# A change to a kernel

A Trainium2 kernel in Tile. Each change is traced through the code before it is run; then its result is given, and at the end why.

## The inputs

From the reference program:

~~~python
D_MODEL = 1024
BATCH = 1
SEQ = 512
DEPTH = 2
GRID_W = 64
N_META = 16
HEAD_DIM = 64
ATTN_HEADS = 8
ATTN_KV_HEADS = 2
ATTN_GROUP = ATTN_HEADS // ATTN_KV_HEADS
ATTN_WIDTH = ATTN_HEADS * HEAD_DIM
ATTN_KV_WIDTH = ATTN_KV_HEADS * HEAD_DIM
NA_HEADS = 8
NA_WIDTH = NA_HEADS * HEAD_DIM
NA_KH_MAX = 8
NA_KW = 16
Q_BLOCK = 128
ROPE_THETA = 10000.0
EPS = 1e-6
IN_SPLITS = (ATTN_WIDTH, ATTN_KV_WIDTH, ATTN_KV_WIDTH, ATTN_WIDTH,
             NA_WIDTH, NA_WIDTH, NA_WIDTH, NA_WIDTH, D_MODEL, D_MODEL)
IN_COLS = ATTN_WIDTH * 2 + ATTN_KV_WIDTH * 2 + NA_WIDTH * 4 + D_MODEL * 2
kernel_name = "hybrid_gqa_natten_gated_encoder"
_drawn_inputs = setup_inputs
def setup_inputs(seed: int = 0) -> dict:
    key = jax.random.key(seed)
    ks = jax.random.split(key, 12)
    f32 = jnp.float32
    x = jax.random.normal(ks[0], (BATCH, SEQ, D_MODEL), f32)
    meta_tokens = jax.random.normal(ks[1], (N_META, D_MODEL), f32)
    norm_g = 1.0 + 0.05 * jax.random.normal(ks[2], (DEPTH, D_MODEL), f32)
    w_in = jax.random.normal(ks[3], (DEPTH, D_MODEL, IN_COLS), f32) * D_MODEL ** -0.5
    q_norm_g = 1.0 + 0.05 * jax.random.normal(ks[4], (DEPTH, HEAD_DIM), f32)
    k_norm_g = 1.0 + 0.05 * jax.random.normal(ks[5], (DEPTH, HEAD_DIM), f32)
    na_rpb = 0.1 * jax.random.normal(ks[6], (DEPTH, NA_HEADS, 2 * NA_KH_MAX - 1, 2 * NA_KW - 1), f32)
    w_o_attn = jax.random.normal(ks[7], (DEPTH, ATTN_WIDTH, D_MODEL), f32) * ATTN_WIDTH ** -0.5
    w_o_na = jax.random.normal(ks[8], (DEPTH, NA_WIDTH, D_MODEL), f32) * NA_WIDTH ** -0.5
    w_out = jax.random.normal(ks[9], (DEPTH, D_MODEL, D_MODEL), f32) * D_MODEL ** -0.5
    final_norm_g = 1.0 + 0.05 * jax.random.normal(ks[10], (D_MODEL,), f32)
    return {"x": x, "meta_tokens": meta_tokens, "norm_g": norm_g, "w_in": w_in,
            "q_norm_g": q_norm_g, "k_norm_g": k_norm_g, "na_rpb": na_rpb,
            "w_o_attn": w_o_attn, "w_o_na": w_o_na, "w_out": w_out,
            "final_norm_g": final_norm_g}
def setup_inputs(seed=0):
    import zlib
    import numpy as np
    out = dict(_drawn_inputs(seed))
    spreads = {}
    factors = {'norm_g': 7.448, 'q_norm_g': 8.0, 'k_norm_g': 8.0, 'na_rpb': 8.0}
    for name, (base, spread) in spreads.items():
        noise = np.random.default_rng([zlib.crc32(name.encode()), seed]).standard_normal(out[name].shape)
        drawn = base * np.exp(spread * noise) if base else spread * noise
        out[name] = __import__('jax').numpy.asarray(drawn.astype(out[name].dtype))
    for name, factor in factors.items():
        out[name] = (out[name] * factor).astype(out[name].dtype)
    return out
~~~

## The kernel

This version passes the check below. Parts that the changes do not touch are left out, as marked.

~~~python
from collections import deque
from contextlib import ExitStack
import numpy as np
import concourse.bass as bass
import concourse.tile as tile
from concourse import mybir
from concourse.masks import make_identity
from concourse._compat import with_exitstack
F32 = mybir.dt.float32
F32R = mybir.dt.float32r
I32 = mybir.dt.int32
AF = mybir.ActivationFunctionType
ALU = mybir.AluOpType
AX = mybir.AxisListType
P = 128
D = 1024
KT = 8
GW, GH = 64, 8
NREAL = GW * GH
NMETA = 16
NTOK = NREAL + NMETA
HALF = NTOK // 2
NKEY = NTOK + 2 * NMETA
LAST = NTOK - P
HD = 64
EPS = 1e-6
NEG = -1e30
DEPTH = 2
GQA_AT = ({"scores": (0, 2), "transposes": (3, 4), "meta": 5, "sums": (5, 7)},
# ... lines 30 to 37 stand in the diff
NCHUNK = 58
LAG = 3
BLK = ((0, 0, 208), (208, 64, 272), (480, 208, 272), (752, 352, 208))
BLK_META = (176, 112, 112, 176)
def _window_index():
    key = list(range(192)) + [-1] * 16 + list(range(192, 320)) + [-1] * 16 + list(range(320, 512)) + [-1] * 16
    idx = np.empty((P, 960), np.int64)
    for b, (base, k0, n) in enumerate(BLK):
        for i in range(n):
            kt = key[k0 + i]
            for p in range(P):
                q = P * b + p
                c, r = q // GH, q % GH
                if kt < 0:
                    v = 466
                else:
                    kc, kr = kt // GH, kt % GH
# ... lines 55 to 58 left out
def _rope_tables():
    p = np.arange(NREAL)
    row = np.concatenate([(p % GH), np.zeros(NMETA)]).astype(np.float32)
    col = np.concatenate([(p // GH), np.zeros(NMETA)]).astype(np.float32)
# ... lines 63 to 65 left out
    cos, sin = np.cos(ang).T, np.sin(ang).T
# ... lines 67 to 70 left out
def trunk_kernel(ctx: ExitStack, tc: tile.TileContext, xT, w, gn, gf, bias, rope, out):
# ... lines 72 to 74 left out
    slots = ctx.enter_context(tc.tile_pool(name="slots", bufs=1))
    tiny = ctx.enter_context(tc.tile_pool(name="tiny", bufs=2))
# ... lines 77 to 79 left out
    ps_t = ctx.enter_context(tc.tile_pool(name="ps_t", bufs=2, space=PS))
    ps_a = ctx.enter_context(tc.tile_pool(name="ps_a", bufs=1, space=PS))
    BUFS = {"h": 16, "M": 16, "O": 8, "K": 4, "T": 2, "R": 2, "B": 9, "E": 6, "G": 8, "KB": 4, "KR": 2, "raw": 3, "whi": 4, "wlo": 4}
    def slot(tag, name, dt=F32):
        return slots.tile([P, NKEY if tag in ("KB", "KR") else NTOK], dt, tag=tag, bufs=BUFS[tag], name=name)
    def bank(pool, name, tag):
        return pool.tile([P, 512], F32, tag=tag, name=name)
    def transposed(ps, src, n=P):
# ... lines 88 to 92 left out
        for _ in range(10):
# ... lines 94 to 112 left out
    g_in = [gains[:, KT * l:KT * (l + 1)] for l in range(DEPTH)]
    g_q = [gains[:, 24 + l:25 + l] for l in range(DEPTH)]
    g_k = [gains[:, 26 + l:27 + l] for l in range(DEPTH)]
    padded = {}
    for kind, (cols, n, dt) in {"ga": (256, 1, F32R), "na": (512, 1, F32R), "mm": (NMETA, 1, F32R), "pm": (32, 1, F32)}.items():
        padded[kind] = deque(cpool.tile([P, cols], dt, name=f"{kind}{i}") for i in range(n))
        for t in padded[kind]:
            nc.gpsimd.memset(t.bitcast(F32) if dt is F32R else t, 0.0)
    def pad_tile(kind):
        padded[kind].rotate(1)
        return padded[kind][0]
    x1d = dpool.tile([NREAL, D], F32, name="x1d")
    def rows(hh):
        return slice(HD * hh, HD * hh + HD), slice(HD - HD * hh, P - HD * hh)
    split_at = {}
    def split(hi, lo, src):
        with tc.high_priority():
            split_at["hi"] = nc.scalar.copy(hi, src)
            split_at["any"] = nc.vector.tensor_sub(lo, src, hi.bitcast(F32))
    def newton(out, x, tmp):
        nc.vector.scalar_tensor_tensor(tmp, out, -0.5, out, op0=ALU.mult, op1=ALU.mult)
        nc.vector.tensor_mul(tmp, tmp, x)
        return nc.vector.scalar_tensor_tensor(out, tmp, 1.5, out, op0=ALU.add, op1=ALU.mult)
# ... lines 136 to 142 stand in the diff
        for j in range(4):
            cols += [KB + j, QB + j, VB + j, ZB + j, ZA + j]
        order += [(l, c, i) for c in cols for i in range(2)]
        if l == 0:
            order = order[1:2] + order[3:]
        for gate, wo in ((GB, WOB), (GA, WOA)):
# ... lines 149 to 156 stand in the diff
        with ExitStack() as held:
            if "load" in split_at:
                held.enter_context(tc.issue_after(split_at["load"].ins))
# ... lines 160 to 189 stand in the diff
            self.phases, self.now, self.todo, self.due, self.every = phases, 0, deque(), {}, None
        def tick(self):
            self.now += 1
            if self.every:
                self.every()
            for part in self.due.pop(self.now, ()):
                part()
            if self.todo and self.now % 4 == self.phases[l] and self.todo[0][0]():
                for after, part in self.todo.popleft()[1]():
                    if after == 0:
                        part()
                    else:
                        self.due.setdefault(self.now + after, []).append(part)
        def later(self, after, part):
            self.due.setdefault(self.now + after, []).append(part)
# ... lines 205 to 207 left out
    side_na, side_gqa = Side(NA_AT_TICK), Side(GQA_AT_TICK)
    def tick():
        side_na.tick()
        side_gqa.tick()
    def product(l, c, rhs, full, halves=(0, 1), name="pp", spans=None):
        ws = [weights(l, c, i) for i in halves]
        n = 4 * len(ws)
        for a, b in spans or (((0, HALF), (HALF, NTOK)) if full else ((0, NREAL),)):
            ps = bank(ps_p, f"{name}{l}_{c}_{a}", "pp")[:, :b - a]
            for i in range(n):
                wh, wl = (t[:, P * (i % 4):P * (i % 4 + 1)] for t in ws[i // 4])
                rh, rl = rhs[i]
                nc.tensor.matmul(ps, wh, rh[:, a:b], start=i == 0, stop=False)
                nc.tensor.matmul(ps, wh, rl[:, a:b], start=False, stop=False)
                nc.tensor.matmul(ps, wl, rh[:, a:b], start=False, stop=i == n - 1)
                if not full and i == 3 and n == 8:
                    tick()
            with tc.high_priority():
                yield ps, a, b
            tick()
    h_last = {}
    def normed(l, k, x, n):
        hi, lo = slot("h", f"hh{l}_{k}", F32R), slot("h", f"hl{l}_{k}", F32R)
        h_last["hi"] = nc.scalar.mul(hi[:, :n], x, g_in[l][:, k:k + 1])
# ... lines 232 to 240 stand in the diff
        return ss
    def token_tiles(n):
        return [P * t for t in range(4)] + ([LAST] if n > NREAL else [])
    def split_squares(ss, n, name, tag="G"):
        sh, sl = slot(tag, f"ssh{name}", F32R), slot(tag, f"ssl{name}", F32R)
        split(sh[:, :n], sl[:, :n], ss[:, :n])
        return sh, sl
    def inverse_rms(ss, n, name):
        tt = token_tiles(n)
        k = len(tt)
        sh, sl = ss
        ps = bank(ps_t, f"ms{name}", "tp")
        for t, a in enumerate(tt):
            for i, v in enumerate((sh, sl)):
# ... lines 255 to 263 stand in the diff
            for ins in done:
                if ins is not None:
                    held.enter_context(tc.issue_after(ins))
            part()
    def piece(c, i):
        raw = slot("K", f"rawp{c}_{i}")[:, :2 * P]
        hi, lo = (slot("O", f"w{'hl'[v]}p{c}_{i}", F32R)[:, :2 * P] for v in range(2))
        nc.sync.dma_start(raw, w[0, c][:, 2 * P * i:2 * P * (i + 1)])
        done[0] = nc.scalar.copy(hi, raw).ins
        done[1] = nc.gpsimd.tensor_sub(lo, raw, hi.bitcast(F32)).ins
        pieces[c, i] = hi, lo
    def half(c):
        weights(0, c, 1, 1)
        done[:] = split_at["weights"]
    def feature(k):
        xs.append(slot("M", f"x0_{k}"))
        nc.sync.dma_start(xs[k], xT[k])
        h.append(normed(0, k, xs[k], NTOK))
        done[0] = h_last["hi"].ins
    for part in ((piece, QA, 0), (feature, 0), (piece, QA + 1, 0), (feature, 1), (piece, QA, 1), (piece, QA + 1, 1),
# ... lines 284 to 298 stand in the diff
        first[c] = [(ps[i] if c == QA else ps[:, i, :HALF], a, b) for i, (a, b) in enumerate(ends)]
    for c, k in sorted(((c, k) for c in first for k in range(KT)), key=lambda x: (x[1] + 2 * (x[0] > QA and x[1] > 3), x[0])):
        wh, wl = (t[:, P * (k % 4):P * (k % 4 + 1)] for t in weights(0, c, k // 4, 1)) if k > 3 else (
            t[:, P * (k % 2):P * (k % 2 + 1)] for t in pieces[c, k // 2])
        for wt, rt in ((wh, 0), (wh, 1), (wl, 0)):
            for ps, a, b in first[c]:
                nc.tensor.matmul(ps, wt, h[k][rt][:, a:b], start=k == 0 and wt is wh and rt == 0,
                                 stop=k == KT - 1 and wt is wl)
    for l in range(DEPTH):
        last = l == DEPTH - 1
        full = not last
        N = NTOK if full else NREAL
        def project(c, full=full, l=l):
            return first[c] if l == 0 and c in first else product(l, c, h, full)
        cos, sin = slot("B", f"cos{l}"), slot("B", f"sin{l}")
        nc.sync.dma_start(cos, rope[0])
        nc.sync.dma_start(sin, rope[1])
        mps = ps_s.tile([P, 2, 512], F32, tag="S", name=f"mh{l}")
        def sum_squares(j, n, qh, ql):
            for i, (a, b) in enumerate(((0, HALF), (HALF, n))):
                for v in (qh, ql):
                    nc.tensor.matmul(mps[:10, i, :b - a], sel_h[j], v[:, a:b], start=j == 0 and v is qh,
# ... lines 321 to 340 stand in the diff
            hi = slot(tag, name, F32R)
            nc.scalar.copy(hi[:, :n], x[:, :n])
            lo = x.bitcast(F32R)
            eng.tensor_sub(lo[:, :n], x[:, :n], hi[:, :n].bitcast(F32))
            return hi, lo
        def move(dst, d, src, s, n):
            nc.sync.dma_start(dst[d, :n].bitcast(F32), src[s, :n].bitcast(F32))
        def stack_q(tag, name, q, n, eng):
            hi, lo = halves_of(tag, name + "b", q, n, eng)
            first = slot(tag, name + "a", F32R)
            move(first, up, hi, up, n)
            move(first, down, lo, up, n)
            move(hi, up, lo, down, n)
            return first, hi
        def stack_k(tag, name, k, n, eng):
            both = []
            for i, t in enumerate(halves_of(tag, name + "h0", k, n, eng)):
                pair = [slot(tag, f"{name}{'hl'[i]}{hh}", F32R) if hh or i else t for hh in range(2)]
                for hh in (1, 0):
                    for to in (up, down):
                        if pair[hh] is not t or to is down:
                            move(pair[hh], to, t, (up, down)[hh], n)
                both.append(pair)
            return list(zip(*both))
        def stack_soon(tag, name, k, n):
            pairs = []
            for hh, r in enumerate((up, down)):
                kh, kl = slot(tag, f"{name}h{hh}", F32R), slot(tag, f"{name}l{hh}", F32R)
                for to in (up, down):
                    if hh and to is up:
                        continue
                    nc.scalar.copy(kh[to, :n], k[r, :n])
                    nc.vector.tensor_sub(kl[to, :n], k[r, :n], kh[to, :n].bitcast(F32))
                    if hh:
                        move(kh, up, kh, down, n)
                        move(kl, up, kl, down, n)
                pairs.append((kh, kl))
            return pairs
        def score(ps, q, k, qs, ks):
            nc.tensor.matmul(ps, q[:, qs], k[0][:, ks], start=True, stop=False)
            nc.tensor.matmul(ps, q[:, qs], k[1][:, ks], start=False, stop=True)
        rbc = slot("R", f"rbc{l}")
        st = {}
# ... lines 384 to 390 stand in the diff
                nc.tensor.transpose(ps[:, P * t:P * (t + 1)], st["rx"][:, t:t + 1].to_broadcast([P, P]), ident)
            nc.scalar.copy(rbc[:, :NREAL], ps)
            ps = bank(ps_t, f"rbm{l}", "tp")
# ... lines 394 to 417 stand in the diff
            nc.vector.tensor_copy(f, st["r3"][:, t, c].rearrange("p t (n h) -> p (t n) h", h=2).unsqueeze(3)
                                  .to_broadcast([P, n, 2, HD]))
            return f.rearrange("p n h d -> p n (h d)")
        def head_means():
            st["msb"] = slot("G", f"msb{l}")
            nc.scalar.copy(st["msb"][:10].rearrange("p (i t) -> p i t", i=2), mps[:10, :, :HALF])
        def head_roots():
            ps = bank(ps_a, f"mt{l}", "avn")
            for t, a in enumerate(token_tiles(NTOK)):
                nc.tensor.transpose(ps[:, 10 * t:10 * t + 10], st["msb"][:10, a:a + P], ident[:10, :10])
            mh = tiny.tile([P, 50], F32, tag="mh", bufs=1, name=f"mh{l}")
            rh = tiny.tile([P, 50], F32, tag="rh", bufs=1, name=f"rh{l}")
            m3, st["r3"] = (t.rearrange("p (t c) -> p t c", t=5) for t in (mh, rh))
            p3 = ps[:, :50].rearrange("p (t c) -> p t c", t=5)
            e3 = st["mx"].unsqueeze(2).to_broadcast([P, 5, 10])
            nc.vector.scalar_tensor_tensor(m3, e3, EPS, p3, op0=ALU.mult, op1=ALU.add)
            rsqrt(st["r3"][:, :, 8:10], m3[:, :, 8:10])
            r, x = (t[:, :, 0:8] for t in (st["r3"], m3))
            tm = tiny.tile([P, 5, 8], F32, tag="tmh", bufs=1, name=f"tmh{l}")
            nc.vector.tensor_scalar(r.bitcast(I32), x.bitcast(I32), -0.5, float(0x5f3759df), op0=ALU.mult, op1=ALU.add)
            with tc.issue_after(newton(r, x, tm).ins):
                st["fk"] = pair_factors(slice(0, 4), slice(8, 10), 4, "k")
                st["fm"] = pair_factors(slice(4, 5), slice(8, 10), 1, "km")
            for _ in range(2):
                newton(r, x, tm)
            st["r8"] = tiny.tile([P, 4, 8], F32, tag="r8", name=f"r8_{l}")
            nc.vector.tensor_scalar_mul(st["r8"], r[:, 0:4], 0.125)
        def keys_scaled():
            ps = bank(ps_t, f"rk{l}", "tp")
            for t in range(4):
                nc.tensor.transpose(ps[:, P * t:P * (t + 1)], st["fk"][:, t], ident)
            nc.vector.tensor_mul(k[:, :NREAL], k[:, :NREAL], ps)
            ps = bank(ps_t, f"rkm{l}", "tp")
            nc.tensor.transpose(ps[:, :P], st["fm"][:, 0], ident)
            nc.vector.tensor_mul(k[:, NREAL:], k[:, NREAL:], ps[:, P - NMETA:P])
            KA2.extend(stack_soon("K", f"KA{l}", k, NTOK))
        def meta_queries():
            ps = bank(ps_t, f"rqm{l}", "tp")
            qm = tiny.tile([P, 4, NMETA], F32, tag="qm", bufs=1, name=f"qm{l}")
# ... lines 457 to 459 left out
            nc.vector.tensor_mul(qm, qmeta, ps.rearrange("p (j t) -> p j t", j=4)[:, :, P - NMETA:])
            t = tiny.tile([P, 2, 2, 32], F32R, tag="Q2m", bufs=1, name=f"Q2m{l}")
            for hh in range(2):
                r, o = rows(hh)
                src = qm[r].rearrange("p (v j) t -> p v (j t)", v=2)
                nc.vector.tensor_copy(t[r, :, hh], src)
                nc.vector.tensor_sub(t[o, :, hh], src, t[r, :, hh].bitcast(F32))
            Q2m.extend(t[:, v].rearrange("p h t -> p (h t)") for v in range(2))
        KA2, Q2m, started = [], [], []
        for after, part in zip(NORM_AT[l]["heads"], (head_means, head_roots, keys_scaled, meta_queries,
                                                  lambda: started.append(1))):
            if full or part is not meta_queries:
                side_gqa.later(after, part)
# ... lines 473 to 479 stand in the diff
            ps = bank(ps_t, f"vt{name}", "tp")
            for i, (u, a, _) in enumerate(tiles):
                nc.tensor.transpose(ps[:n, P * i:P * (i + 1)], v[:, a:a + n], ident)
            u, e = tiles[0][0], len(tiles)
            src = ps[:n, :P * e].rearrange("p (t h d) -> p t h d", t=e, h=2)
            split(out[:n, u:u + e, :, 0], out[:n, u:u + e, :, 1], src)
            if n == 32:
                for p in (slice(0, 16), slice(64, P)):
                    nc.gpsimd.memset(out[p, u].rearrange("p h s d -> p (h s d)").bitcast(F32), 0.0)
# ... lines 489 to 494 stand in the diff
        def silu_gate(tag, c, name):
            t, th = slot(tag, name), slot(tag, name + "t")
            for ps, a, b in project(c):
                nc.vector.scalar_tensor_tensor(t[:, a:b], ps, 0.5, rbc[:, a:b], op0=ALU.mult, op1=ALU.mult)
                nc.scalar.activation(th[:, a:b], t[:, a:b], AF.Tanh)
            nc.vector.scalar_tensor_tensor(t[:, :N], th[:, :N], 1.0, t[:, :N], op0=ALU.add, op1=ALU.mult)
            return t
        def combine(tag, o, hh, av, c0, n):
            r, q = rows(hh)
            t = slot(tag, f"cmb{nc.next_id()}")
            nc.scalar.copy(t[r, :n], av[q, :n])
            nc.vector.tensor_add(o[r, c0:c0 + n], av[r, :n], t[r, :n])
        def gated(tag, o, gate, name):
            hi, lo = slot(tag, name + "h", F32R), slot(tag, name + "l", F32R)
            nc.vector.tensor_mul(o[:, :N], o[:, :N], gate[:, :N])
            split(hi[:, :N], lo[:, :N], o[:, :N])
            return hi, lo
        def rows2(v):
            return v.rearrange("p s d -> p (s d)")
        def split_down(t, tp, rows, a, b):
            with tc.high_priority():
                nc.scalar.copy(t[:rows, a:b], tp)
                nc.vector.tensor_sub(t[rows:2 * rows, a:b], tp, t[:rows, a:b].bitcast(F32))
        zgate, oa, o_t = {}, [None] * 4, {}
        def softmax(q, qs, kv, n, scale, name):
            S = ps_s.tile([P, 2, 512], F32, tag="S", name=f"S{name}")
            for i in range(2):
                score(S[:n, i, :HALF], q, KA2[kv], qs, slice(HALF * i, HALF * (i + 1)))
            st = tiny.tile([P, 4], F32, tag="st", bufs=6, name=f"st{name}")
            p = slot("M", f"P{name}")
            with tc.high_priority():
                nc.vector.tensor_reduce(st[:n, 0:1], S[:n, :, :HALF], axis=AX.XY, op=ALU.max, negate=True)
                nc.vector.tensor_scalar_mul(st[:n, 1:2], st[:n, 0:1], scale)
                nc.scalar.activation(p[:n].rearrange("p (i k) -> p i k", i=2), S[:n, :, :HALF], AF.Exp,
                                     bias=st[:n, 1:2], scale=scale, accum_out=st[:n, 2:3])
# ... lines 530 to 532 left out
        def global_unit(kv, parts, n, name, done):
# ... lines 534 to 536 left out
            def scores(i):
                q, qs, scale = parts[i]
                c["p"].append(softmax(q, qs, kv, n, scale, f"{name}_{i}"))
            def transposes(kt):
                tp = bank(ps_t, f"pt{name}_{kt}", "tp")
                for i in range(per):
                    for t, p in enumerate(c["p"]):
                        o = width * i + n * t
                        transposed(tp[:, o:o + n], p[:n, P * (kt + i):P * (kt + i + 1)], n)
                th, tl = slot("G", f"pth{name}_{kt}", F32R), slot("G", f"ptl{name}_{kt}", F32R)
                split(th[:, :width * per], tl[:, :width * per], tp[:, :width * per])
                for i in range(per):
                    for v in (th, tl):
                        c["t"].append((VA2[:, kt + i, kv], v[:, width * i:width * (i + 1)]))
            def meta_transposes():
                tp = bank(ps_t, f"ptm{name}", "tp")
                for t, p in enumerate(c["p"]):
                    transposed(tp[:32, n * t:n * t + n], p[:n, NTOK - 32:NTOK], n)
                tm = pad_tile("ga")
                split_down(tm, tp[:32, :width], 32, 0, width)
                c["t"].append((VA2[:, 4, kv], tm[:, :width]))
            def sums(first, last):
                if first == 0:
                    c["av"] = bank(ps_a, f"av{name}", "avg")[:, :width]
                for i in range(first, last):
                    nc.tensor.matmul(c["av"], rows2(c["t"][i][0]), c["t"][i][1], start=i == 0, stop=i == 8)
                if last == 9:
                    done(c["av"])
            steps = [(at, lambda i=i: scores(i)) for i, at in zip(range(len(parts)), GQA_AT[l]["scores"])]
            n_t = 4 // per
            for i, (at, then) in enumerate(zip(GQA_AT[l]["transposes"][:n_t], GQA_AT[l]["sums"][-n_t:])):
                steps.append((at, lambda kt=per * i: transposes(kt)))
                f = 2 * per * (i + 1)
                steps.append((then, lambda a=2 * per * i, b=f + (f == 8): sums(a, b)))
# ... lines 571 to 580 stand in the diff
                o_t[j] = slot("T", f"oa{l}_{j}")
            combine("G", o_t[j], hh, av, 256 * i, 256)
            if hh == 1 and i == 1:
                oa[j] = gated("O", o_t[j], zgate[j], f"oa{l}_{j}")
        def start_meta(kv):
            for j in (2 * kv, 2 * kv + 1):
                if j not in o_t:
                    o_t[j] = slot("T", f"oa{l}_{j}")
            return global_unit(kv, [(Q2m[kv], slice(0, 64), 0.125)], 64, f"m{l}_{kv}", lambda av: meta_done(kv, av))
        def start_unit(hd, i):
            parts = [(Q2[hd], slice(P * t, P * (t + 1)), st["r8"][:, t, hd:hd + 1]) for t in (2 * i, 2 * i + 1)]
            return global_unit(hd // 4, parts, P, f"{l}_{hd}_{i}", lambda av: unit_done(hd, i, av))
        for hd in range(8):
            if full and hd % 4 == 1:
                side_gqa.todo.append((lambda started=started: started, lambda kv=hd // 4: start_meta(kv)))
            for i in range(2):
                ok = (lambda started=started: started) if (hd % 2, i) != (1, 1) else (lambda j=hd // 2: j in zgate)
                side_gqa.todo.append((ok, lambda hd=hd, i=i: start_unit(hd, i)))
        ob, kvq, zb = [None] * 4, {}, {}
        def windowed_head(hd):
            j, hh, nm = hd // 2, hd % 2, f"{l}_{hd}"
            c = {}
            def prepare():
                c["bias"] = slots.tile([P, 960], F32, tag="bias", bufs=2, name=f"bias{nm}")
                nc.sync.dma_start(c["bias"], bias[l, hd])
                c["k"], c["q"] = kvq[j]["k2"][hh], kvq[j]["q2"][hh]
            def scores():
                S = ps_s.tile([P, 2, 512], F32, tag="S", name=f"Sb{nm}")
                st = tiny.tile([P, 3, 4], F32, tag="stb", bufs=3, name=f"stb{nm}")
# ... lines 610 to 613 left out
                for b, (base, k0, n) in enumerate(BLK):
                    i, c0 = b // 2, base - 480 * (b // 2)
                    score(S[:, i, c0:c0 + n], c["q"], c["k"], slice(P * b, P * (b + 1)), slice(k0, k0 + n))
                for b, (base, k0, n) in enumerate(BLK):
                    i, c0 = b // 2, base - 480 * (b // 2)
                    with tc.high_priority():
                        nc.vector.tensor_tensor_reduce(pb[b], S[:, i, c0:c0 + n], c["bias"][:, base:base + n], -1.0, 3e38,
                                                       ALU.add, ALU.min, st[:, 0, b:b + 1])
# ... lines 622 to 669 left out
            def sums():
                VB2, o = kvq[j]["v2"], kvq[j]["o"]
                av = bank(ps_a, f"avb{nm}", "avn")
# ... lines 673 to 681 left out
                if full:
                    av = bank(ps_t, f"avbm{nm}", "tp")
# ... lines 684 to 738 left out
        def merge_half(m, t, c, br, out, spans=None):
            for ps, a, b in product(l, c + m // 2, br, full, (m % 2,), f"y{m % 2}", spans):
# ... lines 741 to 743 left out
        for m in range(8 + LAG):
            if m < 8:
                gates[m] = merge_gate(GB, m)
            if m == LAG - 1:
                side_na.finish()
            if m >= LAG:
                mb.append(slot("B", f"mb{l}_{m - LAG}"))
                for _ in merge_half(m - LAG, gates[m - LAG], WOB, ob, mb[m - LAG]):
                    pass
        mixed = []
        for m in range(8 + LAG):
            if m < 8:
                gates[m] = merge_gate(GA, m)
            if m == LAG - 1:
                side_gqa.finish()
            if m >= LAG:
                ma = slot("G", f"ma{l}_{m - LAG}")
                hi, lo = slot("M", f"mxh{l}_{m}", F32R), slot("M", f"mxl{l}_{m}", F32R)
                end = m == 7 + LAG
                for a, b in merge_half(m - LAG, gates[m - LAG], WOA, oa, ma):
                    if (end and full) or b == N:
                        a = a if end else 0
# ... lines 766 to 773 stand in the diff
        for m in range(8):
            while len(xr) < min(8, m + 3):
                xr.append(slot("G", f"xr{l}_{len(xr)}"))
                nc.sync.dma_start(xr[-1], xT[len(xr) - 1])
            x = xr[m]
            for ps, a, b in product(l, WOUT + m, mixed, full):
                nc.vector.scalar_tensor_tensor(x[:, a:b], ps, 0.5, x[:, a:b], op0=ALU.mult, op1=ALU.add)
            xt = slot("O", f"xt{m}")[:, :NREAL]
            nc.vector.transpose(xt, x[:, :NREAL])
            for i in range(4):
                side_gqa.later(28 + 2 * m + i, lambda m=m, a=32 * i, xt=xt: nc.sync.dma_start(
                    x1d.rearrange("(b i) f -> i b f", i=32)[:, :, P * m + a:P * m + a + 32],
# ... lines 786 to 793 stand in the diff
        for t in range(4):
            xs[f, t] = slot("G", f"xf{f}_{t}")[:, :D // 2]
            in_turn(xs[f, t], x1d[P * t:P * (t + 1), cols])
        gb.append(slot("E", f"gb{f}")[:, :D // 2])
# ... lines 798 to 804 stand in the diff
        for t in range(4):
# ... lines 806 to 812 stand in the diff
                nc.tensor.matmul(ps, ml, wh, start=False, stop=kt == KT - 1)
            end = f == 1 and t == 3
            with tc.high_priority():
                for i, (a, b) in enumerate(((0, D // 4), (D // 4, D // 2)) if end else ((0, D // 2),)):
                    nc.vector.scalar_tensor_tensor(x[:, a:b], ps[:, a:b], 0.5, x[:, a:b], op0=ALU.mult, op1=ALU.add)
                    sq = slot("B", f"sqf{f}_{t}_{i}")
                    nc.scalar.activation(sq[:, a:b], x[:, a:b], AF.Square, accum_out=acc[:, t, f + i:f + i + 1])
                    nc.vector.tensor_scalar(ms[:, t:t + 1], acc[:, t, f + i:f + i + 1], 1.0 / D, ms[:, t:t + 1] if f else EPS,
# ... lines 821 to 823 left out
            else:
                rsqrt(rx[:, t:t + 1], ms[:, t:t + 1])
                with tc.high_priority():
                    nc.scalar.mul(xs[0, t], xs[0, t], rx[:, t:t + 1])
                    nc.scalar.dma_start(out[P * t:P * (t + 1), :D // 2], xs[0, t])
                    nc.vector.scalar_tensor_tensor(x, x, rx[:, t:t + 1], gb[1], op0=ALU.mult, op1=ALU.mult)
                    nc.sync.dma_start(out[P * t:P * (t + 1), D // 2:], x)
    side_gqa.finish()
def kernel(x, meta_tokens, norm_g, w_in, q_norm_g, k_norm_g, na_rpb, w_o_attn, w_o_na, w_out, final_norm_g):
# ... lines 833 to 836 left out
    x, meta_tokens, norm_g, w_in, q_norm_g, k_norm_g, na_rpb, w_o_attn, w_o_na, w_out, final_norm_g = (
        np.asarray(a) for a in (x, meta_tokens, norm_g, w_in, q_norm_g, k_norm_g, na_rpb, w_o_attn, w_o_na,
                                w_out, final_norm_g))
    xr = x[0].reshape(GH, GW, D).transpose(2, 1, 0).reshape(D, NREAL)
    xT = np.concatenate([xr, meta_tokens.T], axis=1).reshape(KT, P, NTOK)
    wi = w_in.reshape(DEPTH, KT, P, 42, P).transpose(0, 3, 2, 1, 4)
    wa = w_o_attn.reshape(DEPTH, 4, P, 4, 2, P).transpose(0, 3, 2, 4, 1, 5).reshape(DEPTH, 4, P, KT, P)
# ... lines 844 to 849 stand in the diff
        + [np.concatenate([k_norm_g[l]] * 2)[:, None] for l in range(DEPTH)], axis=1)
    tab = np.concatenate([na_rpb.reshape(DEPTH, 8, 15 * 31),
                          np.broadcast_to(np.array([NEG, 0.0], np.float32), (DEPTH, 8, 2))], axis=2)
    bias = tab[:, :, _window_index()]
    rope = np.stack(_rope_tables())
    gf = np.broadcast_to(final_norm_g, (P, D))
    ins = {"xT": xT, "w": w, "gains": gains, "gf": gf, "bias": bias, "rope": rope}
    nc = _bacc.Bacc("TRN2", target_bir_lowering=False, num_devices=1)
    arrays, aps = {}, {}
    for name, a in ins.items():
        a = np.ascontiguousarray(a)
        arrays[f"in_{name}_dram"] = a
        aps[name] = nc.dram_tensor(f"in_{name}_dram", a.shape, _mybir.dt.from_np(a.dtype), kind="ExternalInput").ap()
    out = nc.dram_tensor("out_0_dram", (NREAL, D), _mybir.dt.float32, kind="ExternalOutput").ap()
    with _tile.TileContext(nc) as tc:
        trunk_kernel(tc, aps["xT"], aps["w"], aps["gains"], aps["gf"], aps["bias"], aps["rope"], out)
    r = _run(nc, [arrays], core_ids=[0])
    got = r.results[0]["out_0_dram"].reshape(GW, GH, D).transpose(1, 0, 2).reshape(1, NREAL, D)
    return np.ascontiguousarray(got)
~~~

## The check

Each version is built for the chip and then run in the instruction-level simulator with its race detector on. The run must end, and the outputs must be finite and agree with the reference within bounds. A version can fail by a data race, a semaphore race, a deadlock, NaN or inf, wrong values, a read of memory that it has not written, or a refusal by the build. The simulator fills memory that was never written with NaN and refuses most reads of bytes that still belong to an earlier tile. Tile gives a tile its slot at its first write; tiles of one tag take their slots in the order in which the code first writes them, while other ready work may be reordered; a deadlock over slots is found when the kernel is built. The race detector takes semaphore waits and drains, with what follows from them, as order. Queue order serves between TensorE's matmuls and transposes, except in the row-tile case below; on another engine it does not order a compute instruction's write after an earlier compute instruction's read, whatever the distance. It also counts as data races, when nothing orders them, two engines on one PSUM bank and 32-partition quadrant, reads included; two matmuls from different row tiles of one tiling mode into one bank and quadrant; and two Pool instructions in which different Q7 cores both read or both write the same 16 partitions, the cores being counted from each operand's start partition. A wait on an engine's compute instruction covers its earlier compute instructions. Most reads of SBUF or PSUM bytes last written under another tensor's name are refused, padding included.

## Change 1, to the kernel above

~~~diff
--- before.py
+++ after.py
@@ -30,8 +30,8 @@
           {"scores": (0, 1), "transposes": (3, 6), "meta": 6, "sums": (5, 7)})
 NA_AT = ({"stages": (0, 2, 5, 5, 5, 7), "values": (3, 4, 6)},
          {"stages": (0, 2, 4, 5, 5, 7), "values": (3, 4, 5)})
-NORM_AT = ({"tokens": (1, 4, 6), "squares": (2, 2, 2, 3, 2), "heads": (2, 3, 5, 8, 6), "values": (1, 3)},
-           {"tokens": (1, 3, 5), "squares": (2, 2, 2, 3, 2), "heads": (2, 3, 5, 8, 6), "values": (1, 3)})
+NORM_AT = ({"tokens": (1, 4, 6), "squares": (2, 2, 2, 3, 2), "heads": (2, 3, 5, 7, 6), "values": (1, 4)},
+           {"tokens": (1, 3, 5), "squares": (2, 2, 2, 3, 2), "heads": (2, 3, 5, 7, 6), "values": (1, 4)})
 GQA_AT_TICK, NA_AT_TICK = (0, 0), (1, 1)
 QA, KA, VA, ZA, QB, KB, VB, ZB, GA, GB = 0, 4, 5, 6, 10, 14, 18, 22, 26, 34
 WOA, WOB, WOUT = 42, 46, 50
@@ -136,7 +136,7 @@
     def rsqrt(out, x):
         with tc.high_priority():
             e = minus_half.unsqueeze(2) if len(x.shape) == 3 else minus_half
-            nc.gpsimd.tensor_tensor(out, x, e.to_broadcast(list(x.shape)), op=ALU.pow)
+            return nc.gpsimd.tensor_tensor(out, x, e.to_broadcast(list(x.shape)), op=ALU.pow)
     order = []
     for l in range(DEPTH):
         cols = [QA, QA + 1, QA + 2, QA + 3, KA, VA]
@@ -149,8 +149,7 @@
             for m in range(8 + LAG):
                 order += [(l, gate + m, 0), (l, gate + m, 1)] if m < 8 else []
                 order += [(l, wo + (m - LAG) // 2, (m - LAG) % 2)] if m >= LAG else []
-        order += [(l, WOUT + m, i) for m in range(8) for i in range(2)]
-    KEEP = ["K"] * 4 + ["KB"] * 3 + ["T"] * 2 + ["O"] * 7
+        order += [(l, WOUT + m, i) for m in range(8) for i in range(2)] if l < DEPTH - 1 else []
     place = {key: i for i, key in enumerate(order)}
     ready = []
     def in_turn(dst, src):
@@ -160,30 +159,32 @@
             split_at["load"] = nc.sync.dma_start(dst, src)
     def weights(l, c, half, ahead=3):
         for l_, c_, i in order[len(ready):place[l, c, half] + ahead]:
-            name, u = f"{l_}_{c_}_{i}", 2 * (c_ - WOUT) + i
-            kept = l_ == DEPTH - 1 and c_ >= WOUT
-            tag = ("raw", "raw", "raw", "whi", "wlo", "whi", "wlo")[u % 7] if kept else "raw"
-            raw = slots.tile([P, 4 * P], F32, tag=tag, bufs=BUFS[tag], name="raw" + name)
-            if kept:
-                c0, kt = WOUT + 4 * (u // KT), u % KT
-                in_turn(raw.rearrange("p (c n) -> p c n", c=4),
-                        w[l_, c0:c0 + 4, :, P * kt:P * (kt + 1)].rearrange("c p n -> p c n"))
-            else:
-                nc.sync.dma_start(raw, w[l_, c_][:, 4 * P * i:4 * P * (i + 1)])
-            hi, lo = (slots.tile([P, 4 * P], F32R, tag="whi", bufs=BUFS["whi"], name="whi" + name),
-                      slots.tile([P, 4 * P], F32R, tag="wlo", bufs=BUFS["wlo"], name="wlo" + name)) if not kept else (
-                slot(tag, name + tag, F32R)[:, :4 * P] for tag in ("h", KEEP[u]))
+            name = f"{l_}_{c_}_{i}"
+            raw = slots.tile([P, 4 * P], F32, tag="raw", bufs=BUFS["raw"], name="raw" + name)
+            nc.sync.dma_start(raw, w[l_, c_][:, 4 * P * i:4 * P * (i + 1)])
+            hi, lo = (slots.tile([P, 4 * P], F32R, tag=tag, bufs=BUFS[tag], name=tag + name) for tag in ("whi", "wlo"))
             cast = nc.scalar.copy(hi, raw)
-            eng = nc.vector if kept and u in (3, 5, 7) else nc.gpsimd
-            sub = eng.tensor_sub(lo, raw, hi.bitcast(F32))
-            if kept and u > 2:
-                tc.add_manual_dep(sub.ins, split_at["any"].ins.name,
-                                  mybir.DependencyInfo(mybir.DependencyClass.Sync, mybir.DependencyReason.DATA))
+            sub = nc.gpsimd.tensor_sub(lo, raw, hi.bitcast(F32))
             split_at["weights"] = cast.ins, sub.ins
-            if eng is nc.gpsimd:
-                split_at["pool"] = sub.ins
             ready.append((hi, lo))
         return ready[place[l, c, half]]
+    LOAD = ["KR", "KR", "bias", "bias", "KB", "T", "T", "raw"]
+    KEEP = ["K"] * 4 + ["KB"] * 3 + ["R"] + ["O"] * 8
+    last_raw, last_w = {}, {}
+    def last_load(us):
+        for u in us:
+            tag = LOAD[u % KT]
+            t = slots.tile([P, 960 if tag == "bias" else 4 * P], F32, tag=tag, bufs=2 if tag == "bias" else BUFS[tag],
+                           name=f"rawl{u}") if tag in ("raw", "bias") else slot(tag, f"rawl{u}")
+            last_raw[u] = t[:, :4 * P]
+            in_turn(last_raw[u], w[DEPTH - 1, WOUT + u % KT][:, 4 * P * (u // KT):4 * P * (u // KT + 1)])
+    def last_split(us):
+        for u in us:
+            hi, lo = (slot(tag, f"wl{u}{tag}", F32R)[:, :4 * P] for tag in ("h", KEEP[u]))
+            cast = nc.scalar.copy(hi, last_raw[u])
+            sub = nc.gpsimd.tensor_sub(lo, last_raw[u], hi.bitcast(F32))
+            split_at["weights"] = cast.ins, sub.ins
+            last_w[u] = hi, lo
     l = 0
     class Side:
         def __init__(self, phases):
@@ -232,9 +233,12 @@
         h_last["lo"] = nc.vector.scalar_tensor_tensor(lo[:, :n], x, g_in[l][:, k:k + 1], hi[:, :n].bitcast(F32),
                                                       op0=ALU.mult, op1=ALU.subtract)
         return hi, lo
+    def squared(first, x, n, name):
+        sq = slot("R" if first else "G", f"sq{name}")
+        h_last["square"] = nc.scalar.activation(sq[:, :n], x, AF.Square)
+        return sq
     def add_squares(ss, x, n, name, eng):
-        sq = slot("R" if ss is None else "G", f"sq{name}")
-        h_last["square"] = nc.scalar.activation(sq[:, :n], x, AF.Square)
+        sq = squared(ss is None, x, n, name)
         if ss is None:
             return sq
         eng.tensor_add(ss[:, :n], ss[:, :n], sq[:, :n])
@@ -255,9 +259,9 @@
                 nc.tensor.matmul(ps[:, 2 * t:2 * t + 2], v[:, a:a + P], mean_d, start=i == 0, stop=i == 1)
         mx = tiny.tile([P, 5], F32, tag="mx", name=f"mx{name}")
         rx = tiny.tile([P, 5], F32, tag="rx", name=f"rx{name}")
-        nc.vector.tensor_scalar_add(mx[:, :k], ps[:, :2 * k].rearrange("p (t i) -> p t i", i=2)[:, :, 0], EPS)
-        rsqrt(rx[:, :k], mx[:, :k])
-        return mx, rx
+        with tc.high_priority():
+            nc.vector.tensor_scalar_add(mx[:, :k], ps[:, :2 * k].rearrange("p (t i) -> p t i", i=2)[:, :, 0], EPS)
+        return mx, rx, rsqrt(rx[:, :k], mx[:, :k])
     pieces, xs, h, done = {}, [], [], [None, None]
     def in_order(part):
         with ExitStack() as held:
@@ -284,15 +288,19 @@
                  (feature, 2), (feature, 3), (half, QA), (feature, 4), (half, QA + 1), (feature, 5), (feature, 6), (feature, 7)):
         in_order(lambda: part[0](*part[1:]))
     def input_squares(ks):
-        for k in ks:
-            total["ss"] = add_squares(total["ss"], xs[k], NTOK, f"0_{k}", nc.vector)
-    total = {"ss": None}
+        return [squared(k == 0, xs[k], NTOK, f"0_{k}") for k in ks]
+    def sum_up(sqs):
+        for sq in sqs:
+            nc.vector.tensor_add(total["ss"], total["ss"], sq)
+    total, late = {}, []
     with tc.issue_after(h_last["hi"].ins), tc.issue_after(h_last["lo"].ins):
-        input_squares(range(3))
+        total["ss"], *sqs = input_squares(range(3))
+        sum_up(sqs)
     with tc.issue_after(h_last["square"].ins):
         weights(0, QA + 2, 1, 1)
     with tc.issue_after(split_at["weights"][0]):
-        input_squares((3, 4, 5, 6))
+        sum_up(input_squares((3, 4)))
+        late.append(input_squares((5, 6)))
     first, ends = {}, ((0, HALF), (HALF, NTOK))
     for c, ps in ((QA, [bank(ps_p, f"pp0_{QA}_{a}", "pp")[:, :HALF] for a, _ in ends]),
                   (QA + 1, ps_s.tile([P, 2, 512], F32, tag="S", name=f"pp0_{QA + 1}"))):
@@ -321,20 +329,22 @@
                                      stop=j == 4 and v is ql, skip_group_check=True)
         def rotated(c, g, full, name):
             n, j = NTOK if full else NREAL, c - QA
-            q, sq, sh = slot("E", f"{name}{l}_{c}"), slot("G", f"{name}s{l}_{c}"), slot("G", f"{name}r{l}_{c}")
+            q, sq = slot("E", f"{name}{l}_{c}"), slot("G", f"{name}s{l}_{c}")
             qh, ql = slot("G", f"{name}h{l}_{c}", F32R), slot("G", f"{name}l{l}_{c}", F32R)
             for ps, a, b in project(c, full):
                 nc.scalar.mul(q[:, a:b], ps, g)
                 nc.scalar.activation(qh[:, a:b], ps, AF.Square)
                 evac["last"] = nc.scalar.activation(sq[:, a:b], ps, AF.Square)
             with tc.high_priority():
-                nc.vector.tensor_sub(ql[:, :n], sq[:, :n], qh[:, :n].bitcast(F32))
+                evac["low"] = nc.vector.tensor_sub(ql[:, :n], sq[:, :n], qh[:, :n].bitcast(F32))
             side_gqa.later(NORM_AT[l]["squares"][j], lambda: sum_squares(j, n, qh, ql))
-            nc.vector.stream_shuffle(sh[:, :n], q[:, :n], [(i + 16) % 32 for i in range(32)])
-            nc.vector.tensor_mul(sh[:, :n], sh[:, :n], sin[:, :n])
-            nc.vector.tensor_mul(q[:, :n], q[:, :n], cos[:, :n])
-            nc.vector.tensor_add(q[:, :n], q[:, :n], sh[:, :n])
-            return q
+            def rotate():
+                sh = slot("G", f"{name}r{l}_{c}")
+                nc.vector.stream_shuffle(sh[:, :n], q[:, :n], [(i + 16) % 32 for i in range(32)])
+                nc.vector.tensor_mul(sh[:, :n], sh[:, :n], sin[:, :n])
+                nc.vector.tensor_mul(q[:, :n], q[:, :n], cos[:, :n])
+                nc.vector.tensor_add(q[:, :n], q[:, :n], sh[:, :n])
+            return q, rotate
         evac = {}
         up, down = slice(0, HD), slice(HD, P)
         def halves_of(tag, name, x, n, eng):
@@ -384,7 +394,11 @@
         def norm_split():
             st["ss"] = split_squares(total["ss"], NTOK, f"{l}")
         def norm_root():
-            st["mx"], st["rx"] = inverse_rms(st["ss"], NTOK, f"{l}")
+            st["mx"], st["rx"], st["root"] = inverse_rms(st["ss"], NTOK, f"{l}")
+        def meta_columns():
+            with tc.issue_after(st["root"].ins):
+                for j in range(4):
+                    nc.gpsimd.tensor_copy(qmeta[:, j], qs[j][:, NREAL:])
         def norm_spread():
             ps = bank(ps_t, f"rb{l}", "tp")
             for t in range(4):
@@ -394,24 +408,35 @@
             nc.tensor.transpose(ps[:, :P], st["rx"][:, 4:5].to_broadcast([P, P]), ident)
             nc.scalar.copy(rbc[:, NREAL:], ps[:, P - NMETA:P])
         Q2, qmeta = [None] * 8, tiny.tile([P, 4, NMETA], F32, tag="qmt", bufs=1, name=f"qmt{l}")
-        def stack_pair(j, q):
+        def stack_pair(j):
             with tc.issue_after(evac["last"].ins):
-                Q2[2 * j:2 * j + 2] = stack_q("M", f"Q2{l}_{j}", q, NREAL, nc.vector)
-        q = None
+                Q2[2 * j:2 * j + 2] = stack_q("M", f"Q2{l}_{j}", qs[j], NREAL, nc.vector)
+        qs, turn = [], None
         for j in range(4):
-            q, before = rotated(QA + j, g_q[l], full, "q"), q
-            if j:
-                stack_pair(j - 1, before)
+            q, rotate = rotated(QA + j, g_q[l], full, "q")
+            qs.append(q)
+            with tc.issue_after(evac["low"].ins):
+                if l == 0 and j < 2:
+                    sum_up(late[j])
+                if l == 0 and j == 0:
+                    turn = rotate
+                    with tc.issue_after(evac["last"].ins):
+                        late.append(input_squares((7,)))
+                else:
+                    if turn:
+                        turn()
+                    turn = None
+                    rotate()
+            if j > 1:
+                stack_pair(j - 2)
             if j == 0:
-                if l == 0:
-                    with tc.issue_after(evac["last"].ins):
-                        input_squares((7,))
                 for after, part in zip(NORM_AT[l]["tokens"], (norm_split, norm_root, norm_spread)):
                     side_gqa.later(after, part)
-            if full:
-                nc.gpsimd.tensor_copy(qmeta[:, j], q[:, NREAL:])
-        k = rotated(KA, g_k[l], True, "k")
-        stack_pair(3, q)
+                if full:
+                    side_gqa.later(5, meta_columns)
+        k, rotate = rotated(KA, g_k[l], True, "k")
+        rotate()
+        stack_pair(2)
         def pair_factors(t, c, n, name):
             f = slot("G", f"pf{name}{l}") if n > 1 else tiny.tile([P, P], F32, tag="pf", bufs=1, name=f"pf{name}{l}")
             f = f[:, :P * n].rearrange("p (n h d) -> p n h d", n=n, h=2)
@@ -473,7 +498,7 @@
         def scaled(tag, c, name, full):
             t = slot(tag, name)
             for ps, a, b in project(c, full):
-                nc.vector.tensor_mul(t[:, a:b], ps, rbc[:, a:b])
+                evac["v"] = nc.vector.tensor_mul(t[:, a:b], ps, rbc[:, a:b])
             return t
         def values(v, out, tiles, name):
             n = tiles[0][2]
@@ -489,6 +514,8 @@
             if n < P:
                 nc.scalar.copy(out[n:2 * n, u:u + e], out[:n, u:u + e].bitcast(F32))
         v = scaled("E", VA, f"va{l}", True)
+        with tc.issue_after(evac["v"].ins):
+            stack_pair(3)
         VA2 = tiny.tile([P, 5, 2, 2, HD], F32R, tag="VA2", bufs=1, name=f"VA2{l}")
         side_gqa.later(NORM_AT[l]["values"][0], lambda v=v, VA2=VA2: values(v, VA2, [(t, P * t, P) for t in range(4)], f"a{l}"))
         side_gqa.later(NORM_AT[l]["values"][1], lambda v=v, VA2=VA2: values(v, VA2, [(4, NTOK - 32, 32)], f"am{l}"))
@@ -571,10 +598,15 @@
             steps.append((GQA_AT[l]["meta"], meta_transposes))
             return sorted(steps, key=lambda x: x[0])
         def meta_done(kv, av):
-            for jj in range(2):
-                for hh in range(2):
-                    c = 32 * hh + 16 * jj
-                    combine("G", o_t[2 * kv + jj], hh, av[:, c:c + 16], NREAL, NMETA)
+            t = slot("G", f"cmb{nc.next_id()}")
+            for hh in range(2):
+                r, q = rows(hh)
+                nc.scalar.copy(t[r, :2 * NMETA], av[q, 2 * NMETA * hh:2 * NMETA * (hh + 1)])
+            for hh in range(2):
+                r, q = rows(hh)
+                for jj in range(2):
+                    c = 2 * NMETA * hh + NMETA * jj
+                    nc.vector.tensor_add(o_t[2 * kv + jj][r, NREAL:], av[r, c:c + NMETA], t[r, NMETA * jj:NMETA * (jj + 1)])
         def unit_done(hd, i, av):
             j, hh = hd // 2, hd % 2
             if j not in o_t:
@@ -766,8 +798,10 @@
                         nc.vector.tensor_add(ma[:, a:b], ma[:, a:b], mb[m - LAG][:, a:b])
                         split(hi[:, a:b], lo[:, a:b], ma[:, a:b])
                 mixed.append((hi, lo))
-                if last and m == 6 + LAG:
-                    weights(l, WOUT + 2, 0, 1)
+                if last and m > 7:
+                    last_split(((0, 1, 2), (3, 4, 5), (6, 7))[m - 8])
+            if last and m == 4:
+                last_load(range(KT))
         if last:
             break
         h, total["ss"], xr = [], None, []
@@ -786,8 +820,7 @@
                     xt[a:a + 32].rearrange("i (b j) -> i b j", j=32)))
             h.append(normed(l + 1, m, x, N))
             total["ss"] = add_squares(total["ss"], x, N, f"{l + 1}_{m}", nc.gpsimd if m < 7 else nc.vector)
-    weights(l, WOUT + 3, 1, 1)
-    behind = split_at["hi"].ins, split_at["weights"][1], split_at["pool"]
+    behind = split_at["hi"].ins, split_at["any"].ins, split_at["weights"][1]
     xs, gb = {}, []
     for f in range(2):
         cols = slice(D // 2 * f, D // 2 * (f + 1))
@@ -798,7 +831,8 @@
         in_turn(gb[f], gf[:, cols])
         if f == 0:
             with tc.issue_after(behind[0]), tc.issue_after(behind[1]), tc.issue_after(behind[2]):
-                weights(l, WOUT + 7, 1, 1)
+                last_load(range(KT, 2 * KT))
+                last_split(range(KT, 2 * KT))
     sums = tiny.tile([P, 50], F32, tag="mh", bufs=1, name="sums")
     acc, ms, rx = sums[:, :12].rearrange("p (t i) -> p t i", i=3), sums[:, 12:16], sums[:, 16:20]
     for f in range(2):
@@ -806,7 +840,7 @@
             x = xs[f, t]
             ps = bank(ps_p, f"pf{f}_{t}", "pp")
             for kt in range(KT):
-                wh, wl = weights(l, WOUT + (KT * f + kt) // 2, kt % 2, 1)
+                wh, wl = last_w[KT * f + kt]
                 mh, ml = (v[:, P * t:P * (t + 1)] for v in mixed[kt])
                 nc.tensor.matmul(ps, mh, wh, start=kt == 0, stop=False)
                 nc.tensor.matmul(ps, mh, wl, start=False, stop=False)
@@ -844,6 +878,7 @@
     wb = w_o_na.reshape(DEPTH, 4, P, 4, 2, P).transpose(0, 3, 2, 4, 1, 5).reshape(DEPTH, 4, P, KT, P)
     wo = w_out.reshape(DEPTH, KT, P, KT, P).transpose(0, 3, 2, 1, 4)
     w = np.concatenate([wi, wa, wb, wo], axis=1).reshape(DEPTH, NCHUNK, P, KT * P)
+    w[DEPTH - 1, WOUT:] = w_out[DEPTH - 1].reshape(KT, P, D)
     gains = np.concatenate(
         [norm_g[l].reshape(KT, P).T for l in range(DEPTH)] + [final_norm_g.reshape(KT, P).T]
         + [np.concatenate([q_norm_g[l]] * 2)[:, None] for l in range(DEPTH)]
~~~

### Trace

1. Hunks in order.
 - `NORM_AT`: the meta-query part moves from +8 to +7, and the second `values` part from +3 to +4.
 - `rsqrt` returns its Pool instruction.
 - `order` loses the last layer's `WOUT` entries. `weights` keeps only the `raw`/`whi`/`wlo` path.
 - `last_load` (tags KR, KR, bias, bias, KB, T, T, raw) and `last_split` (hi in `h`; lo in K×4, KB×3, R, O×8) are new.
 - `squared` is split out. `inverse_rms` returns three values. `input_squares`/`sum_up` defer squares 5, 6 and 7.
 - `rotated` returns `(q, rotate)`. The `meta_columns` part is new. `stack_pair` runs two heads behind.
 - `stack_pair(3)` moves after V. `meta_done` shares one G tile.
 - The loads and splits of the last projection move, `behind` changes, and the host relayouts `w[DEPTH-1, WOUT:]`.

2. Host layout. `w_out[1].reshape(KT,P,D)` gives chunk kt, partition p, all 1024 output columns; WOUT to NCHUNK is 50 to 58, eight chunks. Load u takes chunk `WOUT + u % KT`, columns `512*(u//KT)`. The reader uses `last_w[KT*f+kt]`: u=0 is kt 0, f 0; u=7 is kt 7, f 0; u=15 is kt 7, columns 512 to 1023. Rows kt·128+p match `mixed[kt]`. The values agree.

3. Ticks for l=0. QA and QA+1 come from `first`, so they give no ticks. QA+2 gives 1 and 2, QA+3 gives 3 and 4, KA gives 5 and 6, VA gives 7 and 8. Parts registered at j=0 with now=0: `norm_split` 1, `norm_root` 4, `meta_columns` 5, `norm_spread` 6. Is `total["ss"]` complete at tick 1? `late[0]` (5, 6) is added at j=0, `late[1]` (7) at j=1, both before QA+2 ticks. Complete.

4. `meta_columns` at tick 5 runs inside KA's loop. By then `qs` holds four tiles and `rotate()` of j=3 has been traced, and `st["root"]` exists from tick 4. Does the in-place low half destroy the columns? `lo = x.bitcast(F32R)` overwrites only `[:, :n]` with n=NREAL, so columns 512 to 527 survive `stack_pair(0)` and `stack_pair(1)`. Its Pool operands start at partition 0.

5. Is `rotate` always called, and before stacking? At l=0, j=0 it is saved in `turn`; at j=1 `turn()` runs, then j=1's own. Stacks: j=2 stacks 0, j=3 stacks 1, after K stacks 2, after V stacks 3. At l=1 every head rotates at once. Every stack follows its rotation.

6. E slots (6): q0 to q3, k, va make six. va's first write therefore needs no earlier release in the layer, and `stack_pair(3)`, held behind `evac["v"]`, does not block va itself. V needs `rbc`, traced at tick 6 (l=1: +5), before V. There is no cycle.

7. G slots (8), l=0. Squares 1 to 6 take six; 1 to 4 are freed by sums that wait on nothing later. At j=0 the live set is 5, 6, qh0, sq0, ql0; `low` needs only these, then `sum_up(late[0])` frees 5 and 6, and 7 enters. At j=1: 7, qh0, ql0, qh1, sq1, ql1; after `low` the sum frees 7, and sh0, sh1 come and go. At tick 1 in QA+2: qh0, ql0, qh1, ql1, qh2, sq2 plus ssh, ssl make exactly eight. The next one, ql2, is written after tick 2, where `sum_squares` 0 and 1 free four. It fits.

8. Later parts. Heads register at now=6: `head_means` 8, after `sum_squares(4)` appended earlier at 8; `head_roots` 9, `keys_scaled` 11, `started` 12, meta queries 13. The first unit may start at 12, but the meta unit is third in `todo`, popped at least eight ticks later, so `Q2m` is filled. `values` run at 9 and 12; `VA2[:, 4]` is first used in `meta` steps at least three ticks after a unit starts, and `stack_pair(3)` precedes any unit. No read runs ahead.

9. `meta_done`: columns 32·hh+16·jj equal the old c. The scalar copy writes `t[r, :32]` for both hh, and each add reads 16 of these on the same partitions. One PSUM input per VectorE add; legal.

10. First load, l=1, m=4 of the GA loop: `side_gqa.finish()` ran at m=2 and `side_na.finish()` in the GB loop, so the visible KB, T and bias users are all traced. KR's users are not printed. Widths 560, 960, 528 and 512 all hold 512 columns, and only `[:, :512]` is read.

11. Question: does `rawl7` stop the `raw` tag? It holds one of three slots until `last_split((6, 7))` at m=10, with about ten weight tiles still to load. Its split needs `h` slots, freed by GA gate 7, which needs those weights. Under strict rotation this would be a cycle; with slots taken from the tag's free ones, two continue to serve. Each of the two is freed by its cast and subtraction, which wait on `whi`/`wlo` alone. The cycle does not form under free-slot allocation.

12. Splits at m=8, 9, 10. `h`: eight pairs fill 16, last read by gate 7 at m=7, so eight hi tiles follow, then eight more. K×4 follow KA2. KB: `rawl4` plus wl4 to wl6 make four; `rawl12` takes `rawl4`'s after its split. R: `rbc1` and wl7 make two, the sum-of-squares tile having ended in `norm_split`. O×8 follow the eight `oa` tiles, whose last reader is the final GA half, traced before. All counts close.

13. `behind` orders splits 8 to 15 after the last mixed split and after Pool's split of u=7. Both precede it in code; nothing later is awaited.

14. Forecast: no fault found. The riskiest new access is `rawl7` in tag `raw`, closed by `BUFS["raw"]` of 3 leaving two circulating slots; unprinted users of KR and E leave some doubt, in the form of a slot deadlock.

Verdict before the run: it passes the check (chance of passing: 77 in 100).

### Result

The version passed the check.

## Why change 1 passed

A near version read memory that it had not written, or went out of bounds:

~~~text
RuntimeError: Attempt to read data for sbuf tensor rbc0_345 (id: 74) accessed memory that's uninitialized
~~~

From that version to this one:

~~~diff
--- before.py
+++ after.py
@@ -31,5 +31,5 @@
 NA_AT = ({"stages": (0, 2, 5, 5, 5, 7), "values": (3, 4, 6)},
          {"stages": (0, 2, 4, 5, 5, 7), "values": (3, 4, 5)})
-NORM_AT = ({"tokens": (1, 4, 7), "squares": (2, 2, 2, 3, 2), "heads": (2, 3, 5, 7, 6), "values": (1, 4)},
+NORM_AT = ({"tokens": (1, 4, 6), "squares": (2, 2, 2, 3, 2), "heads": (2, 3, 5, 7, 6), "values": (1, 4)},
            {"tokens": (1, 3, 5), "squares": (2, 2, 2, 3, 2), "heads": (2, 3, 5, 7, 6), "values": (1, 4)})
 GQA_AT_TICK, NA_AT_TICK = (0, 0), (1, 1)
@@ -137,5 +137,5 @@
         with tc.high_priority():
             e = minus_half.unsqueeze(2) if len(x.shape) == 3 else minus_half
-            nc.gpsimd.tensor_tensor(out, x, e.to_broadcast(list(x.shape)), op=ALU.pow)
+            return nc.gpsimd.tensor_tensor(out, x, e.to_broadcast(list(x.shape)), op=ALU.pow)
     order = []
     for l in range(DEPTH):
@@ -260,7 +260,7 @@
         mx = tiny.tile([P, 5], F32, tag="mx", name=f"mx{name}")
         rx = tiny.tile([P, 5], F32, tag="rx", name=f"rx{name}")
-        nc.vector.tensor_scalar_add(mx[:, :k], ps[:, :2 * k].rearrange("p (t i) -> p t i", i=2)[:, :, 0], EPS)
-        rsqrt(rx[:, :k], mx[:, :k])
-        return mx, rx
+        with tc.high_priority():
+            nc.vector.tensor_scalar_add(mx[:, :k], ps[:, :2 * k].rearrange("p (t i) -> p t i", i=2)[:, :, 0], EPS)
+        return mx, rx, rsqrt(rx[:, :k], mx[:, :k])
     pieces, xs, h, done = {}, [], [], [None, None]
     def in_order(part):
@@ -345,6 +345,4 @@
                 nc.vector.tensor_mul(q[:, :n], q[:, :n], cos[:, :n])
                 nc.vector.tensor_add(q[:, :n], q[:, :n], sh[:, :n])
-                if full and name == "q":
-                    nc.gpsimd.tensor_copy(qmeta[:, j], q[:, NREAL:])
             return q, rotate
         evac = {}
@@ -397,5 +395,9 @@
             st["ss"] = split_squares(total["ss"], NTOK, f"{l}")
         def norm_root():
-            st["mx"], st["rx"] = inverse_rms(st["ss"], NTOK, f"{l}")
+            st["mx"], st["rx"], st["root"] = inverse_rms(st["ss"], NTOK, f"{l}")
+        def meta_columns():
+            with tc.issue_after(st["root"].ins):
+                for j in range(4):
+                    nc.gpsimd.tensor_copy(qmeta[:, j], qs[j][:, NREAL:])
         def norm_spread():
             ps = bank(ps_t, f"rb{l}", "tp")
@@ -431,4 +433,6 @@
                 for after, part in zip(NORM_AT[l]["tokens"], (norm_split, norm_root, norm_spread)):
                     side_gqa.later(after, part)
+                if full:
+                    side_gqa.later(5, meta_columns)
         k, rotate = rotated(KA, g_k[l], True, "k")
         rotate()
~~~

The place most easily broken is the trace-time schedule of `rbc`. In layer 0, QA and QA+1 come from `first` and give no ticks, so the token parts are registered with `now` at 0. `product` yields each span before its `tick()`: QA+2 gives ticks 1 and 2, QA+3 gives 3 and 4, KA gives 5 and 6. V's first span is then yielded, and `nc.vector.tensor_mul(t[:, a:b], ps, rbc[:, a:b])` reads `rbc` before tick 7.

With `"tokens": (1, 4, 6)`, `norm_spread` writes `rbc0` at tick 6, after KA's second span and before that read. The near version had `(1, 4, 7)`: V's first read was traced before the write, so the message names `rbc0` as uninitialized. The message does not name the reader; V's multiply is likely. The other differing lines (`return`, priority, `meta_columns`) do not write `rbc`.

The deciding order comes from the code; the refusal of a read of unwritten memory comes from the check and the message. The kernel before the change also had 6. In layer 1 the part is at +5, the fifth of the six ticks that QA+1 to QA+3 give, hence before V as well.

On a chip. No chip run of this version is shown, and a pass in the simulator leaves that open.

The trace in hindsight. The forecast was right. Step 6 decided it, in "V needs `rbc`, traced at tick 6 (l=1: +5), before V", resting on the tick count in step 3. Step 14 named `rawl7` instead as the riskiest access. Recounted: ten weight tiles remain after m=4, and the meta unit is popped at tick 20, eight after 12. The pass settles, for this build, step 11's question whether `rawl7` blocks the `raw` tag, and step 14's doubt over KR and E. Step 11 rested on assumed free-slot allocation, and step 10 left KR's unprinted users open.

To carry over. When a change shifts deferred parts by ticks, count the ticks up to the first reader of what each part writes, noting that the reader of a yielded span runs before that span's tick.
